# A change to a kernel

A Trainium2 kernel in raw Bass. Each change is traced through the code before it is run; then its result is given, and at the end why.

## The inputs

From the reference program:

~~~python
D_MODEL = 2048
BATCH = 1
SEQ = 256
DEPTH = 1
D_MIX = D_MODEL
HG_DK = 128
HG_DV = 128
HG_WIDTH = D_MIX // 2
HG_HEADS = HG_WIDTH // HG_DV
HG_QK = HG_HEADS * HG_DK
GDN_DK = 128
GDN_DV = 128
GDN_WIDTH = D_MIX - HG_WIDTH
GDN_HEADS = GDN_WIDTH // GDN_DV
GDN_QK = GDN_HEADS * GDN_DK
CONV_K = 4
CHUNK = 64
D_FF = 4 * D_MODEL
N_MOD = 6
EPS = 1e-6
HG_COLS = 2 * HG_QK + 2 * HG_WIDTH
GDN_CONV_CH = 2 * GDN_QK + GDN_WIDTH
GDN_COLS = GDN_CONV_CH + GDN_WIDTH + 2 * GDN_HEADS
IN_COLS = HG_COLS + GDN_COLS
HEAD_DIM = 64
Q_BLOCK = 128
RMS_EPS = 1e-6
MASK_VALUE = -1e30
ALIBI_MAX_EXP = 8.0
FOX_HEADS = 7
NSA_HEADS = 8
NSA_KV_GROUPS = 2
NSA_CMP_LEN = 32
NSA_CMP_STRIDE = 16
NSA_SEL_BLOCK = 64
NSA_TOP_N = 16
NSA_WINDOW = 512
NSA_FORCE_SCORE = 1e4
DIL_CONFIGS = ((128, 1), (512, 4), (2048, 16))
DIL_HEADS_PER_GROUP = 3
DIL_HEADS = DIL_HEADS_PER_GROUP * len(DIL_CONFIGS)
DIFF_HEADS = 4
DIFF_QK_DIM = 64
DIFF_V_DIM = 2 * DIFF_QK_DIM
NSA_KV = NSA_KV_GROUPS * HEAD_DIM
def setup_inputs(seed=0):
    out = dict(first_inputs(seed))
    for name, value in second_inputs(seed + 1).items():
        if name != "x":
            out[name + "_2"] = value
    return out
def setup_inputs(seed=0):
    import zlib
    import numpy as np
    out = dict(_drawn_inputs(seed))
    spreads = {}
    factors = {'post_mix_norm': 3.46,
     'pre_ffn_norm': 3.545,
     'post_ffn_norm': 3.823,
     'hg_norm': 4.441,
     'gdn_norm': 5.573,
     'ada_b_2': 2.953,
     'norm_mix_g_2': 8.0,
     'norm_ffn_g_2': 8.0,
     'fox_f_bias_2': 40.287,
     'nsa_cmp_pos_2': 7.829,
     'diff_lambda_2': 6.421,
     'diff_subln_g_2': 49.244,
     'final_norm_g_2': 21.22}
    for name, (base, spread) in spreads.items():
        noise = np.random.default_rng([zlib.crc32(name.encode()), seed]).standard_normal(out[name].shape)
        drawn = base * np.exp(spread * noise) if base else spread * noise
        out[name] = __import__('jax').numpy.asarray(drawn.astype(out[name].dtype))
    for name, factor in factors.items():
        out[name] = (out[name] * factor).astype(out[name].dtype)
    return out
~~~

## The kernel

This version passes the check below. Parts that the changes do not touch are left out, as marked.

~~~python
from contextlib import ExitStack
import numpy as np
import concourse.bass as bass
from concourse import mybir
ALU = mybir.AluOpType
ACT = mybir.ActivationFunctionType
AX = mybir.AxisListType
F32 = mybir.dt.float32
F32R = mybir.dt.float32r
I32 = mybir.dt.int32
P = 128
SEQ = 256
TT = SEQ // P
D = 2048
KT = D // P
# ... lines 16 to 18 left out
HALVES = 2
TURN = 8
KG = 4
CW = 512
NT = CW // P
HH = 8
LEVELS = [64, 32, 16, 8, 4, 2, 1]
HQ, HF, HI, HG, GQ, GK, GV, GG = range(0, 64, 8)
VEC_PARTS = [("b_ada", 96), ("norms", 82), ("conv", 96), ("b_ada_2", 96), ("norms_2", 49), ("pos", 64)]
VEC_AT = {}
# ... lines 29 to 32 left out
C_PREMIX, C_POSTMIX, C_PREFFN, C_POSTFFN = (VEC_AT["norms"] + 16 * n for n in range(4))
# ... lines 34 to 39 left out
    def __init__(self, sem):
        self.sem, self.n = sem, 0
    def mark(self, ins):
        self.n += 1
        ins.then_inc(self.sem, 1)
        return self.n
# ... lines 46 to 53 left out
    def __init__(self, source, unit, turns, first):
        self.source, self.unit, self.turns, self.first = source, unit, turns, first
        self.by_rows = False
        self.groups = unit * turns
# ... lines 58 to 75 left out
        at = slice(half * rows, (half + 1) * rows)
# ... lines 77 to 92 left out
def level_mask(nc, core, pool, mask, low, n):
    L = LEVELS[n]
# ... lines 95 to 106 left out
ASLOTS = 4
FIRST_ASLOTS = 10
# ... lines 109 to 113 left out
def add_bias(nc, core, which, chunk, chunks, bank=ADA_BANK):
    at, n = NT * chunk, NT * chunks
    bias = (C_BADA, C_BADA2)[which] + at
    sums = ada_column(which, chunk)
# ... lines 118 to 121 left out
    chunks = rows.shape[1]
    parts = rows.rearrange("p c (t g) -> p (c t) g", g=P // FOLD)
    for g in range(P // FOLD):
        ins = nc.tensor.matmul(core.ps[FOLD * g:FOLD * (g + 1), bank, column:column + NT * chunks], core.fold[:],
                               parts[:, :, g], start=True, stop=True, skip_group_check=True)
    return ins
class Ada:
    def __init__(self, ctx, nc, core, parts, turns, slots=ASLOTS, ring=None, acc=None, folded=True, rows=None):
        self.slots, self.landed, self.folded = slots, core.ada_landed[slots], folded
        self.nc, self.core, self.turns = nc, core, turns
        self.parts = [(w.rearrange("(g k p) n -> p g k n", p=P, k=AK), which, chunk0, stride)
                      for w, which, chunk0, stride in parts]
        self.per_turn = len(parts)
# ... lines 135 to 140 left out
        self.acc = acc if acc is not None else sb(f"ada_sums_{self.chunks0}", [P, self.per_turn, 2, CW])
# ... lines 142 to 152 left out
        _, which, chunk0, stride = self.parts[c]
        at, first = next((at, first) for of, first, _, at in self.groups if of == which)
# ... lines 155 to 170 left out
    def multiply(self, dve, i):
        for s in range(self.per_turn * KT):
            self.step(dve, i, s)
    def step(self, dve, i, s):
        nc, core, n = self.nc, self.core, self.per_turn
        c, k = s // KT, s % KT
        which = self.parts[c][1]
# ... lines 178 to 187 left out
        acc = self.acc[:, c, k % 2, :]
# ... lines 189 to 210 left out
        nc, core = self.nc, self.core
        _, which, chunk0, stride = self.parts[c]
# ... lines 213 to 222 left out
        nc, core, chunks = self.nc, self.core, self.turns * self.per_turn
        pe.wait_ge(core.ada_sums_ready, self.chunks0 + chunks)
        for which, first, n, at in self.groups:
# ... lines 226 to 233 left out
        for _, which, chunk0, stride in self.parts:
            for i in range(self.turns):
                add_bias(self.nc, self.core, which, chunk0 + i * stride, 1)
PE_CHUNKS, PE_BANK, TURN_CHUNK = (6, 7), 6, 3
# ... lines 238 to 243 left out
        kt = KG * kg + k
# ... lines 245 to 254 left out
    at, sums = NT * chunk, NT * PE_CHUNKS.index(chunk)
# ... lines 256 to 268 left out
        ins = nc.scalar.activation(core.hT[:, k, :], core.hT[:, k, :], ACT.Identity, bias=core.mod[:, 0, k:k + 1])
# ... lines 270 to 447 left out
LAST_LOADS = 2
# ... lines 449 to 452 left out
    def __init__(self, sems, name, n, roots):
        self.name = name
        self.y_squared, self.y_summed, self.y_scaled, self.x_added, self.x_squared, self.x_summed, self.root, \
            self.x_scaled, self.squares_added = sems
        self.ys, self.sums, self.adds, self.roots, self.tiles = KT * n, n, 8 * n, roots, KT * n
# ... lines 458 to 463 left out
        ins = nc.tensor.matmul(core.ps[:, bank, 0:SEQ], core.ones[:], squares(k), start=(k == 0), stop=(k == KT - 1),
                               skip_group_check=True)
    return ins
class Additions:
    def __init__(self, nc, core, link, squares, ready, points, sum_point):
        self.nc, self.core, self.link, self.squares, self.ready = nc, core, link, squares, ready
        self.points, self.sum_point = points, sum_point
        self.last = max(points)
        self.tiles = points[self.last][0]
    def on_dve(self, dve, i, q):
        if (i, q) not in self.points:
            return
        tiles, additions = self.points[i, q]
        dve.wait_ge(*self.ready(tiles))
        v = self.core.dve
        for to, first, n in additions:
            at = self.squares(to, n)
            v.link(dve, self.nc.vector.tensor_tensor(at, at, self.squares(first, n), ALU.add))
        if (i, q) == self.last:
            dve.sem_inc(self.link.squares_added, 1)
    def wait(self, pe):
        pe.wait_ge(self.link.squares_added, self.link.sums + 1)
class YSquares:
    y_stays = True
    def __init__(self, nc, core, link, squares, points, sum_point):
        self.nc, self.core, self.link = nc, core, link
        self.squares = lambda k: squares(k, 1)[:, 0, :]
        self.added = Additions(nc, core, link, squares, lambda tiles: (link.y_squared, link.ys + tiles), points,
                               sum_point)
        self.summed = self.added.tiles
    def square(self, k, acc):
        self.nc.scalar.activation(self.squares(k), acc, ACT.Square).then_inc(self.link.y_squared, 1)
    def square_last(self, n, acc):
        self.square(KT - NT + n, acc)
    def on_act(self, act, i, q):
        pass
    def on_dve(self, dve, i, q):
        self.added.on_dve(dve, i, q)
# ... lines 502 to 519 left out
class XSquares:
    y_stays = False
    def __init__(self, nc, core, link, at, square_points, sum_points, gained=None, points=None, sum_point=None):
        self.nc, self.core, self.link, self.at, self.gained = nc, core, link, at, gained
        self.square_points, self.sum_points = square_points, sum_points
        self.summed = sum(len(tiles) for tiles in sum_points.values())
        self.added = None
        if points:
            self.added = Additions(nc, core, link, lambda k, n: core.big[:, at + k:at + k + n, :],
                                   lambda tiles: (link.x_squared, link.adds + tiles // 2), points, sum_point)
            self.summed += self.added.tiles
    def squares(self, k):
        return self.core.big[:, self.at + k, :]
    def square(self, n, size=2):
        first = 2 * n
        self.nc.scalar.activation(self.core.big[:, self.at + first:self.at + first + 2 * size, :],
                                  self.core.xT[:, first:first + 2 * size, :], ACT.Square
                                  ).then_inc(self.link.x_squared, size)
    def on_act(self, act, i, q):
        for n, half, evicted in self.square_points.get((i, q), ()):
            act.wait_ge(self.core.free[half], evicted)
            self.square(2 * n)
            if self.gained is not None:
                for k in range(4 * n, 4 * n + 4):
                    self.nc.scalar.activation(self.core.hT[:, k, :], self.core.xT[:, k, :], ACT.Copy,
                                              scale=self.core.cols[:, self.gained + k:self.gained + k + 1])
    def on_dve(self, dve, i, q):
        if self.added:
            self.added.on_dve(dve, i, q)
# ... lines 549 to 560 left out
    def root(self, act):
        pass
    def invert(self, dve):
        pass
    def sum(self, pe, tiles):
# ... lines 566 to 573 stand in the diff
        self.x, self.x0 = x, x0
        sb = lambda name, shape: ctx.enter_context(self.nc.sbuf_tensor(f"{name}_{self.link.name}", shape, F32))
# ... lines 576 to 578 left out
    def sums(self, pe):
        link = self.link
        keep_warm(self.nc, self.core, pe, 8 if self.y is None else 14)
        for k in range(self.x_squares.summed, KT, 2):
            pe.wait_ge(link.x_squared, link.adds + k // 2 + 1)
            ins = self.x_squares.sum(pe, range(k, k + 2))
        ins.then_inc(link.x_summed, 1)
        keep_warm(self.nc, self.core, pe, 14)
# ... lines 587 to 597 left out
    def high(self, act, n):
# ... lines 599 to 603 left out
        nc, core, v = self.nc, self.core, self.core.dve
# ... lines 605 to 613 left out
    def add_y(self, dve):
        if self.y is None:
            return
        nc, core, link, hT = self.nc, self.core, self.link, self.core.hT
# ... lines 618 to 624 stand in the diff
        for n in range(4):
            if n < 3:
                scale_y(n + 1)
            dve.wait_ge(link.y_scaled, link.adds // 2 + n + 1)
            if n == 3:
                dve.sem_inc(core.free[1], NT)
# ... lines 631 to 646 left out
    def low(self, dve, k):
        dve.wait_ge(self.core.x_high, KT * self.x0 + k + 1)
# ... lines 649 to 659 stand in the diff
    halves_of = lambda q: (q % 2, q // 2) if wide else (q // per_chunk, q % per_chunk)
    last_group = [st.unit - 2, st.unit - 1] if wide else [per_chunk - 1, 2 * per_chunk - 1]
    def place(q, k):
        c, group = halves_of(q)
# ... lines 664 to 669 stand in the diff
            "p (s k n) -> p s k n", s=ASLOTS, k=AK)
        ada = Ada(ctx, nc, core, ada, with_ada, ring=ring) if ada else None
        x = ctx.enter_context(nc.sbuf_tensor(f"h_parts_{g0}", [P, depth if wide else KT, 2, SEQ], F32R))
        w = ctx.enter_context(nc.sbuf_tensor(f"weight_parts_{g0}", [P, depth, 2, CW], F32R))
# ... lines 674 to 676 left out
        def loop(eng, first, end):
            if wide or st.turns == 2:
                yield from range(first, end)
            elif first < end:
                with eng.Fori(first, end) as i:
                    yield i
        def x_slot(i, kt):
            return (i * (KG * st.unit // 2) + kt) % depth if wide else kt
# ... lines 685 to 698 stand in the diff
                    step(eng, i, NT * c + nt, acc(c, nt)).then_inc(core.free[c], 1)
        def empty_rest(eng, which, i):
            empty(eng, which, i, chunks - 1)
# ... lines 702 to 707 left out
        def _(act):
            def high_x(n):
                if not wide:
                    tiles = slice(4 * n, 4 * n + 4)
                    nc.scalar.activation(x[:, tiles, 0, :], core.hT[:, tiles, :], ACT.Copy).then_inc(core.x_high, 4)
            def high(i, q):
                fills = st.unit // RING
                for k in range(0, KG, take):
                    act.wait_ge(core.landed[q % RING][k // take], i * (16 * fills) + 16 * ((st.first + q) // RING + 1))
                    c, kt = place(q, k)
                    held = (KG * q + k) % depth
# ... lines 719 to 781 left out
        def _(dve):
            def low_x(n):
                if not wide:
                    tiles = slice(4 * n, 4 * n + 4)
                    dve.wait_ge(core.x_high, KT * x0 + 4 * (n + 1))
                    nc.vector.tensor_tensor(x[:, tiles, 1, :], core.hT[:, tiles, :], x[:, tiles, 0, :].bitcast(F32),
                                            ALU.subtract).then_inc(core.x_low, 4)
            def low(i, q, with_sums):
                for k in range(0, KG, take):
                    c, kt = place(q, k)
                    held = (KG * q + k) % depth
                    dve.wait_ge(core.high_ready, row_tile(i, q, k) + take)
                    if wide and c == 0:
                        at = slice(x_slot(i, kt), x_slot(i, kt) + take)
                        nc.vector.tensor_tensor(x[:, at, 1, :], core.big[:, kt:kt + take, :],
                                                x[:, at, 0, :].bitcast(F32), ALU.subtract)
# ... lines 798 to 809 stand in the diff
                    if leaving:
# ... lines 811 to 816 stand in the diff
                entry.add_y(dve)
                low(0, 0, False)
                entry.invert(dve)
# ... lines 820 to 852 left out
            if leaving:
# ... lines 854 to 863 stand in the diff
                        first, last = kt == 0, kt == tiles_per_turn // 2 - 1
# ... lines 865 to 878 stand in the diff
                        pe.wait_ge(core.used, i * (HALVES * st.unit) + (HALVES * (st.first + q) + k // take + 1))
                        for nt in range(NT):
                            nc.tensor.matmul(accs[nt], w[:, held, 0, cols[nt]], xk[:, 1, :], start=False, stop=False,
                                             skip_group_check=True)
                            ins = nc.tensor.matmul(accs[nt], w[:, held, 1, cols[nt]], xk[:, 0, :], start=False,
                                                   stop=(last and nt % 2 == 1), skip_group_check=True)
# ... lines 885 to 892 stand in the diff
                turn(0)
# ... lines 894 to 902 left out
        if ada:
            @block.gpsimd
            def _(pool):
                if ring is not None:
                    pool.wait_ge(core.x_low, KT * (x0 + 1))
                ada.first_loads(pool)
# ... lines 909 to 915 stand in the diff
    COUNT = 6
    def __init__(self, ctx, nc, uses):
        self.at, self.order = {}, []
        seen = {"act": 0, "dve": 0}
        for name, engine in uses:
            seen[engine] += 1
            self.at[name] = len(self.order)
            self.order.append((engine, seen[engine]))
        self.filled = ctx.enter_context(nc.semaphore("bank_filled"))
        self.emptied = {e: ctx.enter_context(nc.semaphore(f"bank_emptied_{e}")) for e in seen}
    def bank(self, name):
        return self.at[name] % self.COUNT
    def wait_empty(self, pe, name):
        before = self.at[name] - self.COUNT
        if before >= 0:
            engine, n = self.order[before]
# ... lines 932 to 934 left out
class Ring:
    def __init__(self, ctx, nc, name, banks):
        self.banks, self.order, self.at = banks, [], {}
        self.claimed, self.released = {"act": 0, "dve": 0}, {"act": 0, "dve": 0}
        self.filled = ctx.enter_context(nc.semaphore(f"{name}_filled"))
        self.emptied = {e: ctx.enter_context(nc.semaphore(f"{name}_emptied_{e}")) for e in self.claimed}
    def claim(self, pe, name, engine):
        before = len(self.order) - len(self.banks)
# ... lines 943 to 946 left out
        self.at[name] = len(self.order)
# ... lines 948 to 960 left out
class Pace:
    def __init__(self, programs):
        self.slot, self.programs = -1, programs
# ... lines 964 to 976 left out
def phase_in_1(nc, core, w_ada, w_in):
    st = core.streams["in_1"]
    big, ps, hT = core.big, core.ps, core.hT
# ... lines 980 to 986 left out
    f0, x0 = list(core.claimed), core.split_phases
# ... lines 988 to 997 left out
    def place(k):
        return k // 2, k % 2, 2 * (k % 2) + k // 2
    with ExitStack() as ctx:
# ... lines 1001 to 1005 left out
        X = ctx.enter_context(nc.sbuf_tensor("scaled", [P, 2, HH * SEQ], F32))
# ... lines 1007 to 1011 left out
        ada = Ada(ctx, nc, core, [(w_ada, 0, 2 * NT, 1)], LAST, IN_1_ASLOTS, ring,
                  rows=core.mod[:].rearrange("p w n -> p (w n)")[:, 2 * NMOD - LAST * NT * P // FOLD:2 * NMOD].rearrange(
                      "p (c b) -> p c b", c=LAST))
# ... lines 1015 to 1021 left out
        def acc(c, nt):
            return ps[:, 2 * c + nt // 2, (nt % 2) * SEQ:(nt % 2 + 1) * SEQ]
# ... lines 1024 to 1236 left out
            def silu(part, first, slot):
                yield from pace.until(slot)
                act.wait_ge(s["convolved"], part + 1)
                nc.scalar.activation(flat(GQ + part * HH, HH), hT[:, first:first + HH, :].rearrange("p a b -> p (a b)"),
                                     ACT.Silu).then_inc(s["conv_act"], 1)
# ... lines 1242 to 1294 left out
        def _(dve):
# ... lines 1296 to 1345 left out
            def level(l):
                L = P if l == 0 else LEVELS[l - 1]
# ... lines 1348 to 1457 left out
def phase_gdn(nc, core, w_ada):
    big, ps = core.big, core.ps
# ... lines 1460 to 1480 left out
    with ExitStack() as ctx:
# ... lines 1482 to 1484 left out
        sem = lambda n: ctx.enter_context(nc.semaphore(n))
# ... lines 1486 to 1492 left out
        rows = ctx.enter_context(nc.sbuf_tensor("gdn_rows", [HH, 2, SEQ], F32))
# ... lines 1494 to 1502 left out
        ada = Ada(ctx, nc, core, [(w_ada, 0, chunk, 1) for chunk in GDN_CHUNKS], 1)
# ... lines 1504 to 1553 left out
                    ins = nc.scalar.activation(KTOK[:, 4 * n + j, :], quad_ps(("kt", n))[:, j, :], ACT.Copy,
                                               scale=pc[:, 5, 4 * n + j:4 * n + j + 1])
# ... lines 1556 to 1651 left out
                fill(("ks", n), [(quad_ps(("ks", n))[:, j, :], big[:, GK + 4 * n + j, P:SEQ], S[:, 4 * n + j, :],
                                  True, True) for j in range(4)])
# ... lines 1654 to 1677 left out
        def _(dve):
# ... lines 1679 to 1732 left out
                                          quad_ps(("nt", n))).then_inc(banks.emptied["dve"], 1)
# ... lines 1734 to 1771 left out
            for n in range(2):
# ... lines 1773 to 1775 left out
                    ins = nc.vector.scalar_tensor_tensor(out=R[:, HH + h, :], in0=quad_ps(("ks", n))[:, j, :],
                                                         scalar=pc[:, 6, h:h + 1], in1=R[:, HH + h, :],
                                                         op0=ALU.mult, op1=ALU.add)
                ins.then_inc(banks.emptied["dve"], 1)
                dve.wait_ge(banks.emptied["dve"], n_dve[("ks", n)])
                dve.sem_inc(r1_ready, 1)
# ... lines 1782 to 1790 left out
            for n, at in enumerate(quarters):
                dve.wait_ge(v.sem, gated + n)
                dve.wait_ge(rs_ready, n + 1)
                v.mark(nc.vector.tensor_tensor(o[:, at], o[:, at], GB[:, at], ALU.mult))
# ... lines 1795 to 1812 stand in the diff
    def sum(self, pe, tiles):
        for k in tiles:
            for t in range(TT):
                ins = self.nc.tensor.matmul(self.core.ps[:, SUMS_COLUMNS, t:t + 1],
                                            self.squares(k)[:, t * P:(t + 1) * P], self.core.ones[:, 0:1],
                                            start=(k == 0 and t == 0), stop=(k == KT - 1 and t == TT - 1),
                                            skip_group_check=True)
# ... lines 1820 to 1825 left out
def phase_write_out(nc, core, link, x_squares, out):
# ... lines 1827 to 1830 left out
    with ExitStack() as ctx:
        gained, turned, copied_act, copied_dve, stored = (ctx.enter_context(nc.semaphore(n)) for n in (
# ... lines 1833 to 1856 left out
        def _(act):
# ... lines 1858 to 1862 left out
            for n in range(0, NB, 2):
                act.wait_ge(turned, n + 1)
                dst, src, scale = block_of(n)
                nc.scalar.activation(dst, src, ACT.Copy, scale=scale).then_inc(copied_act, 1)
        @block.vector
        def _(dve):
# ... lines 1869 to 1875 left out
            for n in range(1, NB, 2):
                dve.wait_ge(turned, n + 1)
                dst, src, scale = block_of(n)
# ... lines 1879 to 1929 left out
    for piece, part in units:
# ... lines 1931 to 1939 left out
        at, width, _ = IN_2[2 * i + q // 4]
# ... lines 1941 to 1981 left out
    st = core.streams["in_2"]
    g0, x0 = core.split_groups, core.split_phases
    big, ps, tok = core.big, core.ps, tokens(core)
    chunks = [placed(pieces) for _, _, pieces in IN_2]
# ... lines 1986 to 1995 left out
    def row_tile(c, kt):
        return KG * (g0 + 4 * c) + kt
# ... lines 1998 to 2572 left out
class LateHeads:
    BANK = 5
    def __init__(self, nc, core, squared, summed, root, scaled, squares_at, roots_at):
        self.nc, self.core = nc, core
        self.squared, self.summed, self.rooted, self.scaled = squared, summed, root, scaled
        flat = lambda at: core.big[:, at:at + DIFF, :].rearrange("p a b -> p (a b)")
        self.squares, self.roots = flat(squares_at), flat(roots_at)
        self.heads = core.hT[:, KT - DIFF:KT, :].rearrange("p a b -> p (a b)")
    def square(self, act):
        self.nc.scalar.activation(self.squares, self.heads, ACT.Square).then_inc(self.squared, 1)
    def sums(self, pe):
        pe.wait_ge(self.squared, 1)
        for n in range(2):
            self.nc.tensor.matmul(self.core.ps[:, self.BANK + n, :], self.core.ones[:],
                                  self.squares[:, 512 * n:512 * n + 512], start=True, stop=True,
                                  skip_group_check=True).then_inc(self.summed, 1)
# ... lines 2589 to 2613 left out
def build(nc, t, out):
    with ExitStack() as ctx:
        core = Core()
        sb = lambda name, shape, dt=F32: ctx.enter_context(nc.sbuf_tensor(name, shape, dt))
        sem = lambda name: ctx.enter_context(nc.semaphore(name))
        core.ps = ctx.enter_context(nc.psum_tensor("accumulators", [P, 8, 512], F32))
        core.xT = sb("x_t", [P, KT, SEQ])
        core.hT = sb("h_t", [P, KT, SEQ])
        core.big = sb("wide", [P, 64, SEQ])
        core.ring = sb("weights", [P, RING, KG, CW])
        core.rows_ring = core.ring[:].rearrange("p s k n -> p s (k n)").rearrange("p s (k n) -> p s k n", n=2 * CW)
        core.cols = sb("small_vectors", [P, N_VEC])
        core.mod = sb("modulation", [P, 2, NMOD])
        core.c_act = sb("c_act", [P, 2 * KT])
        core.aff = sb("affine", [P, 1, KT])
        core.rs = sb("inv_rms", [P, SEQ])
        core.ident, core.ones = (sb(n, [P, P]) for n in ("ident", "ones"))
        core.pick = sb("pick", [HH, HH, P])
        core.eps, core.one = sb("eps", [P, 1]), sb("one", [P, 1])
        core.fold = sb("fold", [P, FOLD])
        core.used = sem("weights_used")
        core.landed = [[sem(f"weights_landed_{s}_half_{h}") for h in range(HALVES)] for s in range(RING)]
        core.free = [sem("low_accumulators_free"), sem("high_accumulators_free")]
        core.tile_ready, core.relu_steps = sem("tile_ready"), sem("relu_steps")
        core.act, core.dve, core.pool = (Chain(sem(f"{n}_steps")) for n in ("scalar", "vector", "pool"))
        core.x_high, core.x_low, core.high_ready, core.low_ready, core.parts_used = (
# ... lines 2640 to 2645 stand in the diff
        core.scaled = sem("input_scaled")
        core.ada_landed = {n: [sem(f"ada_landed_{n}_{s}") for s in range(n)] for n in (IN_1_ASLOTS, ASLOTS, FIRST_ASLOTS)}
        core.ada_landed_n = {IN_1_ASLOTS: 0, ASLOTS: 0, FIRST_ASLOTS: 0}
        core.ada_steps, core.ada_sums_ready, core.ada_sums_taken = (
            sem(f"ada_{n}") for n in ("steps", "sums_ready", "sums_taken"))
# ... lines 2651 to 2653 left out
        gate, up = (t[n][0].rearrange("(g k p) n -> p g k n", p=P, k=KG) for n in ("ffn_w_gate_2", "ffn_w_up_2"))
        w_ada, w_ada_2 = t["w_ada"][0], t["ada_w_2"][0]
# ... lines 2656 to 2671 left out
        def into_squared(dst, squares):
            def step(eng, i, tile, acc):
                k = i * (2 * NT) + tile
                squares.square(k, acc)
                return nc.scalar.activation(dst[:, k, :], acc, ACT.Copy)
            return step
        def add_to_x(gate):
            def step(eng, i, tile, acc):
                k = i * (2 * NT) + tile
                x = core.xT[:, bass.ds(k, 1), :].rearrange("p a b -> p (a b)")
# ... lines 2682 to 2693 stand in the diff
        core.up_mask = for_mixing("up_mask", [P, len(LEVELS), P])
        core.gates = for_mixing("gates", [HH, 2 * SEQ])
# ... lines 2696 to 2704 left out
        links = [sem(n) for n in ("y_squared", "y_summed", "y_scaled", "x_added", "x_squared", "x_summed", "root",
                                  "x_scaled", "squares_added")]
        after_out_1, after_ff_2, after_out_2, after_down = (Link(links, name, n, roots) for n, (name, roots) in enumerate((
            ("after_out_1", 0), ("after_ff_2", 2), ("after_out_2", 4), ("after_down", 5))))
# ... lines 2709 to 2725 stand in the diff
        evicted = lambda half, turns: NT + core.claimed[half] + NT * turns
        x_squares = XSquares(nc, core, after_out_2, 0,
                             {(0, 6): [(0, 0, evicted(0, 1))], (1, 2): [(1, 1, evicted(1, 1))],
                              (1, 6): [(2, 0, evicted(0, 2))]},
                             {}, points={(1, 4): (8, [(0, 4, 4)]), (1, 7): (12, [(0, 8, 4), (0, 2, 2), (0, 1, 1)])},
# ... lines 2731 to 2745 stand in the diff
          "c_2", "ada_w_2", "ada_b_2", "norm_mix_g_2", "norm_ffn_g_2", "w_in_2", "fox_f_bias_2", "nsa_cmp_w1_2",
# ... lines 2747 to 2760 left out
~~~

## The check

Each version is built for the chip and then run in the instruction-level simulator with its race detector on. The run must end, and the outputs must be finite and agree with the reference within bounds. A version can fail by a data race, a semaphore race, a deadlock, NaN or inf, wrong values, a read of memory that it has not written, or a refusal by the build. The simulator fills memory that was never written with NaN and refuses most reads of bytes that still belong to an earlier tile. The race detector takes semaphore waits and drains, with what follows from them, as order. Queue order serves between TensorE's matmuls and transposes, except in the row-tile case below; on another engine it does not order a compute instruction's write after an earlier compute instruction's read, whatever the distance. It also counts as data races, when nothing orders them, two engines on one PSUM bank and 32-partition quadrant, reads included; two matmuls from different row tiles of one tiling mode into one bank and quadrant; and two Pool instructions in which different Q7 cores both read or both write the same 16 partitions, the cores being counted from each operand's start partition. A wait on an engine's compute instruction covers its earlier compute instructions. Most reads of SBUF or PSUM bytes last written under another tensor's name are refused, padding included.

## Change 1, to the kernel above

~~~diff
--- before.py
+++ after.py
@@ -566,8 +566,8 @@
         return sum_tiles(self.nc, self.core, pe, SUMS_X, self.squares, tiles)
 class Entry:
     def __init__(self, nc, core, link, gain, which, shift, scale, x_squares, y_squares=None, y=None, y_gain=None,
-                 y_gate=None):
-        self.nc, self.core, self.link = nc, core, link
+                 y_gate=None, last_y=None):
+        self.nc, self.core, self.link, self.last_y = nc, core, link, last_y
         self.gain, self.which, self.shift, self.scale = gain, which, shift, scale
         self.x_squares, self.y_squares, self.y, self.y_gain, self.y_gate = x_squares, y_squares, y, y_gain, y_gate
     def allocate(self, ctx, x, x0):
@@ -618,7 +618,7 @@
         def scale_y(n):
             y = self.y[:, 4 * n:4 * n + 4, :]
             if n == 3:
-                y = core.ps[:, 2:4, :].rearrange("p b (a t) -> p (b a) t", t=SEQ)
+                y = self.last_y
             nc.vector.tensor_tensor(hT[:, 4 * n:4 * n + 4, :], y, bcast(self.rs[:], 4), ALU.mult
                                     ).then_inc(link.y_scaled, 1)
         scale_y(0)
@@ -649,11 +649,109 @@
         self.nc.vector.scalar_tensor_tensor(out=self.x[:, k, 1, :], in0=self.core.hT[:, k, :],
                                             scalar=self.shift_of(k), in1=self.x[:, k, 0, :].bitcast(F32),
                                             op0=ALU.add, op1=ALU.subtract).then_inc(self.core.x_low, 1)
-def phase_split_product(nc, core, name, following, chunk_steps, ada=None, ada_turns=None, entry=None, leaving=None, late=None):
+class Eviction:
+    def __init__(self, nc, core, c):
+        self.nc, self.core, self.c = nc, core, c
+    def begin(self, tile_done, main, rest, rests0, chunks):
+        self.tile_done, self.main, self.rest = tile_done, main, rest
+        self.rests0, self.chunks, self.free0 = rests0, chunks, self.core.claimed[self.c]
+    def take_rest(self, act, i, nt, to):
+        self.tile_done(act, i, self.c, nt)
+        self.nc.scalar.activation(to, self.rest(nt), ACT.Copy).then_inc(self.core.rests_out, 1)
+    def add_main(self, dve, i, nt, to):
+        dve.wait_ge(self.core.rests_out, i * (self.chunks * NT) + (self.rests0 + NT * self.c + nt + 1))
+        self.nc.vector.tensor_tensor(to, self.main(self.c, nt), to, ALU.add).then_inc(self.core.free[self.c], 1)
+    def wait_added(self, eng, i, nt):
+        eng.wait_ge(self.core.free[self.c], i * NT + (self.free0 + NT + nt + 1))
+class SquaredEviction(Eviction):
+    def __init__(self, nc, core, c, dst, squares):
+        super().__init__(nc, core, c)
+        self.dst, self.squares = dst, squares
+    def on_act(self, act, i):
+        first = i * (2 * NT) + NT * self.c
+        for nt in range(NT):
+            self.take_rest(act, i, nt, self.dst[:, first + nt, :])
+        for nt in range(NT):
+            self.wait_added(act, i, nt)
+            self.squares.square(first + nt, self.dst[:, first + nt, :])
+    def on_dve(self, dve, i):
+        for nt in range(NT):
+            self.add_main(dve, i, nt, self.dst[:, i * (2 * NT) + NT * self.c + nt, :])
+class ReluEviction(Eviction):
+    def __init__(self, nc, core, c, sums):
+        super().__init__(nc, core, c)
+        self.sums = sums
+    def on_act(self, act, i):
+        nc, core = self.nc, self.core
+        for nt in range(NT):
+            self.take_rest(act, i, nt, self.sums[:, nt, :])
+        for nt in range(NT):
+            self.wait_added(act, i, nt)
+            nc.scalar.activation(self.sums[:, nt, :], self.sums[:, nt, :], ACT.Relu).then_inc(core.relu_steps, 1)
+        for nt in range(NT):
+            tile = NT * self.c + nt
+            act.wait_ge(core.relu_steps, i * (2 * NT) + (tile + 1))
+            nc.scalar.activation(core.big[:, bass.ds(i * (2 * NT) + tile, 1), :], self.sums[:, nt, :].unsqueeze(1),
+                                 ACT.Square)
+    def on_dve(self, dve, i):
+        for nt in range(NT):
+            self.add_main(dve, i, nt, self.sums[:, nt, :])
+class EvictionToX(Eviction):
+    def __init__(self, nc, core, c, gate):
+        super().__init__(nc, core, c)
+        self.gate = gate
+    def add_to_x(self, i, nt, part):
+        k = i * (2 * NT) + NT * self.c + nt
+        return self.nc.vector.scalar_tensor_tensor(out=self.core.xT[:, k, :], in0=part,
+                                                   scalar=self.core.mod[:, 1, k + self.gate:k + self.gate + 1],
+                                                   in1=self.core.xT[:, k, :], op0=ALU.mult, op1=ALU.add)
+    def on_act(self, act, i):
+        pass
+    def on_dve(self, dve, i):
+        v = self.core.dve
+        for nt in range(NT):
+            self.tile_done(dve, i, self.c, nt)
+            v.mark(self.add_to_x(i, nt, self.main(self.c, nt)))
+        for nt in range(NT):
+            dve.wait_ge(v.sem, v.n - NT + nt + 1)
+            self.add_to_x(i, nt, self.rest(nt)).then_inc(self.core.free[self.c], 1)
+class GateEviction(Eviction):
+    def __init__(self, nc, core, gate, gate_ready, gate_used):
+        super().__init__(nc, core, 0)
+        self.gate, self.gate_ready, self.gate_used = gate, gate_ready, gate_used
+    def on_act(self, act, i):
+        for nt in range(NT):
+            act.wait_ge(self.gate_used, i * NT + (nt + 1))
+            self.take_rest(act, i, nt, self.gate[:, nt, :])
+        for nt in range(NT):
+            self.wait_added(act, i, nt)
+            self.nc.scalar.activation(self.gate[:, nt, :], self.gate[:, nt, :], ACT.Silu).then_inc(self.gate_ready, 1)
+    def on_dve(self, dve, i):
+        for nt in range(NT):
+            self.add_main(dve, i, nt, self.gate[:, nt, :])
+class UpEviction(Eviction):
+    def __init__(self, nc, core, sums, gate, gate_ready, gate_used):
+        super().__init__(nc, core, 1)
+        self.sums, self.gate, self.gate_ready, self.gate_used = sums, gate, gate_ready, gate_used
+    def on_act(self, act, i):
+        for nt in range(NT):
+            act.wait_ge(self.gate_used, i * NT + (nt + 1))
+            self.take_rest(act, i, nt, self.sums[:, nt, :])
+    def on_dve(self, dve, i):
+        for nt in range(NT):
+            self.add_main(dve, i, nt, self.sums[:, nt, :])
+        for nt in range(NT):
+            self.wait_added(dve, i, nt)
+            dve.wait_ge(self.gate_ready, i * NT + (nt + 1))
+            self.nc.vector.tensor_tensor(self.core.big[:, bass.ds(i * NT + nt, 1), :],
+                                         self.sums[:, nt, :].unsqueeze(1), self.gate[:, nt, :].unsqueeze(1), ALU.mult
+                                         ).then_inc(self.gate_used, 1)
+def phase_split_product(nc, core, name, following, last_step, evictions=None, ada=None, ada_turns=None, entry=None,
+                        leaving=None, late=None):
     st = core.streams[name]
     tr0, f0 = core.tiles_ready_n, list(core.claimed)
     g0, x0 = core.split_groups, core.split_phases
-    chunks = len(chunk_steps)
+    chunks = 2
     per_chunk = st.unit // chunks
     tiles_per_turn = KG * st.unit
     wide = per_chunk > 4
@@ -664,6 +762,7 @@
         return c, KG * group + k
     depth = 2 * KG
     take = depth // KG
+    signals = 1 if wide else NT - 1
     with ExitStack() as ctx:
         with_ada = (ada_turns or st.turns) if ada else 0
         ring = None if wide else core.hT[:].rearrange("p a b -> p (a b)").rearrange(
@@ -685,14 +784,28 @@
         def row_tile(i, q, k):
             return i * tiles_per_turn + (KG * (g0 + q) + k)
         def acc(c, nt):
+            if not wide:
+                return core.ps[:, nt, 0:SEQ]
             return core.ps[:, 2 * c + nt // 2, (nt % 2) * SEQ:(nt % 2 + 1) * SEQ]
+        def rest(nt):
+            return core.ps[:, nt, SEQ:2 * SEQ]
+        def with_rests(i, c):
+            return not wide and not (leaving and isinstance(i, int) and i == st.turns - 1 and c == chunks - 1)
         def tile_done(eng, i, c, nt):
-            if nt < 2:
-                eng.wait_ge(core.tile_ready, i * chunks + (tr0 + c + 1))
+            if nt < (2 if wide else NT - 1):
+                eng.wait_ge(core.tile_ready, i * (chunks * signals) + (tr0 + c * signals + (1 if wide else nt + 1)))
             else:
                 eng.wait_ge(core.parts_used, row_tile(i, last_group[c] + 1, 0))
+        for e in evictions or ():
+            e.begin(tile_done, acc, rest, core.rests_n, chunks)
         def empty(eng, which, i, c):
-            on, step = chunk_steps[c]
+            if with_rests(i, c):
+                if which == "act":
+                    evictions[c].on_act(eng, i)
+                else:
+                    evictions[c].on_dve(eng, i)
+                return
+            on, step = last_step
             if on == which:
                 for nt in range(NT):
                     tile_done(eng, i, c, nt)
@@ -798,12 +911,15 @@
                     ins = nc.vector.tensor_tensor(w[:, held:held + take, 1, :], core.ring[:, q % RING, k:k + take, :],
                                                   w[:, held:held + take, 0, :].bitcast(F32), ALU.subtract)
                     ins.then_inc(core.used, 1)
-                    start = 4 if entry and isinstance(i, int) and i == 0 else 1
-                    if with_sums and start <= q < st.unit - 1:
-                        n, slots, at = (ada.per_turn * KT, KG * (st.unit - 1 - start) // take,
-                                        (KG * (q - start) + k) // take)
-                        for s in range(n * at // slots, n * (at + 1) // slots):
-                            ada.step(dve, i, s)
+                    if wide or q != last_group[0] + 1:
+                        sums(i, q, k, with_sums)
+            def sums(i, q, k, with_sums):
+                start = 4 if entry and isinstance(i, int) and i == 0 else 1
+                if with_sums and start <= q < st.unit - 1:
+                    n, slots, at = (ada.per_turn * KT, KG * (st.unit - 1 - start) // take,
+                                    (KG * (q - start) + k) // take)
+                    for s in range(n * at // slots, n * (at + 1) // slots):
+                        ada.step(dve, i, s)
             def turn(i, with_sums, first=1):
                 for q in range(first, st.unit):
                     low(i, q, with_sums)
@@ -811,6 +927,9 @@
                         leaving.on_dve(dve, i, q)
                     if q == last_group[0] + 1:
                         empty(dve, "dve", i, 0)
+                        if not wide:
+                            for k in range(0, KG, take):
+                                sums(i, q, k, with_sums)
             done, last = 0, st.turns - 1
             if entry:
                 entry.factors(dve)
@@ -854,10 +973,59 @@
                 leaving.invert(dve)
         @block.tensor
         def _(pe):
+            def parts_ready(i, q, k):
+                c, kt = place(q, k)
+                if entry:
+                    if c == 0 and isinstance(i, int) and i == 0:
+                        pe.wait_ge(core.x_low, KT * x0 + kt + 1)
+                elif c == 0 and k == 0:
+                    pe.wait_ge(core.x_low, KT * x0 + 4 * (kt // 4 + 1))
+                pe.wait_ge(core.high_ready, row_tile(i, q, k) + 1)
+            def group(i, q):
+                c = q // per_chunk
+                two = with_rests(i, c)
+                by_tiles = q in last_group or (q in (0, per_chunk) and not (isinstance(i, int) and i + q == 0))
+                every_k, every_nt = list(range(KG)), list(range(NT))
+                batches = [(every_k, [nt]) for nt in every_nt] if by_tiles else [([k], every_nt) for k in every_k]
+                for n, (ks, nts) in enumerate(batches):
+                    for k in ks:
+                        kt, held = place(q, k)[1], (KG * q + k) % depth
+                        if n == 0 or not by_tiles:
+                            parts_ready(i, q, k)
+                        for nt in nts:
+                            if kt == 0:
+                                if isinstance(i, int) and i + c == 0:
+                                    pe.wait_ge(core.free[0], f0[0] + NT)
+                                pe.wait_ge(core.free[1 - c], i * NT + (f0[1 - c] + NT * c + nt + 1))
+                            high = w[:, held, 0, nt * P:(nt + 1) * P]
+                            if two:
+                                nc.tensor.matmul(core.ps[:, nt, :], high, x[:, kt].rearrange("p a t -> p (a t)"),
+                                                 start=(kt == 0), stop=False, skip_group_check=True)
+                            else:
+                                for part in range(2):
+                                    nc.tensor.matmul(acc(c, nt), high, x[:, kt, part, :], start=(kt == 0 and part == 0),
+                                                     stop=False, skip_group_check=True)
+                    for k in ks:
+                        kt, held = place(q, k)[1], (KG * q + k) % depth
+                        if n == 0 or not by_tiles:
+                            pe.wait_ge(core.used, i * (HALVES * st.unit) + (HALVES * (st.first + q) + k // take + 1))
+                        for nt in nts:
+                            ins = nc.tensor.matmul(rest(nt) if two else acc(c, nt), w[:, held, 1, nt * P:(nt + 1) * P],
+                                                   x[:, kt, 0, :], start=False, stop=(kt == KT - 1),
+                                                   skip_group_check=True)
+                            if nt == NT - 1:
+                                ins.then_inc(core.parts_used, 1)
+                            elif kt == KT - 1:
+                                ins.then_inc(core.tile_ready, 1)
             def turn(i):
                 for q in range(st.unit):
                     if leaving:
                         leaving.on_pe(pe, i, q)
+                    if not wide:
+                        group(i, q)
+                        if late and i == 0 and q == 0:
+                            late.sums(pe)
+                        continue
                     for k in range(KG):
                         c, kt = place(q, k)
                         accs = [acc(c, nt) for nt in range(NT)]
@@ -865,14 +1033,12 @@
                         cols = [slice(nt * P, (nt + 1) * P) for nt in range(NT)]
                         held = (KG * q + k) % depth
                         xk = x[:, x_slot(i, kt)]
-                        if entry:
-                            if c == 0 and isinstance(i, int) and i == 0:
-                                pe.wait_ge(core.x_low, KT * x0 + kt + 1)
-                        elif not wide and c == 0 and k == 0:
-                            pe.wait_ge(core.x_low, KT * x0 + 4 * (kt // 4 + 1))
                         pe.wait_ge(core.high_ready, row_tile(i, q, k) + 1)
                         for nt in range(NT):
                             if first and nt % 2 == 0:
+                                if i == 0:
+                                    pe.wait_ge(core.free[1 - c], f0[1 - c] + NT)
+                                    pe.wait_ge(core.free[c], f0[c] + NT)
                                 pe.wait_ge(core.free[c], i * NT + (f0[c] + nt + 2))
                             nc.tensor.matmul(accs[nt], w[:, held, 0, cols[nt]], xk[:, 0, :],
                                              start=(first and nt % 2 == 0), stop=False, skip_group_check=True)
@@ -885,8 +1051,6 @@
                             if last and nt == 1:
                                 ins.then_inc(core.tile_ready, 1)
                         ins.then_inc(core.parts_used, 1)
-                    if late and i == 0 and q == 0:
-                        late.sums(pe)
             done = 0
             if entry:
                 entry.sums(pe)
@@ -909,7 +1073,9 @@
                 ada.other_loads(pool)
     core.split_groups += st.groups
     core.split_phases += 0 if wide else 1
-    core.tiles_ready_n += chunks * st.turns
+    core.tiles_ready_n += chunks * signals * st.turns
+    if not wide:
+        core.rests_n += NT * (chunks * st.turns - (1 if leaving else 0))
     for c in range(chunks):
         core.claimed[c] += NT * st.turns
 class Banks:
@@ -1795,18 +1961,13 @@
             dve.wait_ge(v.sem, v.n)
             ada.add_biases(dve)
 def phase_swiglu(nc, core, entry, w_ada_2):
-    f0 = list(core.claimed)
     with ExitStack() as ctx:
-        gate = ctx.enter_context(nc.sbuf_tensor("gate", [P, NT, SEQ], F32))
-        def silu(act, i, nt, acc):
-            act.wait_ge(core.free[1], i * NT + (f0[1] + nt + 1))
-            return nc.scalar.activation(gate[:, nt, :], acc, ACT.Silu)
-        def multiply(dve, i, tile, acc):
-            nt = tile - NT
-            dve.wait_ge(core.free[0], i * NT + (f0[0] + NT + nt + 1))
-            return nc.vector.tensor_tensor(core.big[:, bass.ds(i * NT + nt, 1), :], acc.unsqueeze(1),
-                                           gate[:, nt, :].unsqueeze(1), ALU.mult)
-        phase_split_product(nc, core, "gate_up", "down", [("act", silu), ("dve", multiply)],
+        gate, sums = (ctx.enter_context(nc.sbuf_tensor(n, [P, NT, SEQ], F32)) for n in ("gate", "up_sums"))
+        gate_ready, gate_used = (ctx.enter_context(nc.semaphore(n)) for n in ("gate_ready", "gate_used"))
+        nc.vector.sem_inc(gate_used, NT)
+        phase_split_product(nc, core, "gate_up", "down", None,
+                            [GateEviction(nc, core, gate, gate_ready, gate_used),
+                             UpEviction(nc, core, sums, gate, gate_ready, gate_used)],
                             ada=[(w_ada_2, 1, 20, 1)], ada_turns=4, entry=entry)
 SUMS_COLUMNS = 7
 class ColumnSquares(XSquares):
@@ -2640,6 +2801,7 @@
             sem(n) for n in ("x_high_ready", "x_low_ready", "high_ready", "low_ready", "parts_used"))
         core.split_groups, core.split_phases = 0, 0
         core.tiles_ready_n, core.claimed = 0, [0, 0]
+        core.rests_out, core.rests_n = sem("rests_out"), 0
         core.ada_chunks, core.ada_folded = 0, 0
         core.ada_folds = sem("ada_folds")
         core.norm_sems = [sem(n) for n in ("squares_ready", "sums_ready", "root_ready")]
@@ -2682,12 +2844,6 @@
                 return nc.vector.scalar_tensor_tensor(out=x, in0=acc, scalar=core.mod[:, 1, bass.ds(k + gate, 1)],
                                                       in1=x, op0=ALU.mult, op1=ALU.add)
             return step
-        def square_relu(eng, i, tile, acc):
-            nc.scalar.activation(acc, acc, ACT.Relu).then_inc(core.relu_steps, 1)
-            eng.wait_ge(core.relu_steps, i * (2 * NT) + (tile + 1))
-            return nc.scalar.activation(core.big[:, bass.ds(i * (2 * NT) + tile, 1), :], acc.unsqueeze(1), ACT.Square)
-        def on(engine, step):
-            return [(engine, step)] * 2
         mixing = ctx.enter_context(ExitStack())
         for_mixing = lambda name, shape: mixing.enter_context(nc.sbuf_tensor(name, shape, F32))
         core.lb = for_mixing("lower_bounds", [P, 2, HH])
@@ -2709,17 +2865,20 @@
         y = core.big[:, KT:2 * KT, :]
         y_squares = YSquares(nc, core, after_out_1, lambda k, n: core.big[:, k:k + n, :],
                              {(1, 3): (8, [(0, 4, 4)]), (1, 6): (12, [(0, 8, 4), (0, 2, 2), (0, 1, 1)])}, (1, 7))
-        phase_split_product(nc, core, "out_1", "ff_1", on("act", into_squared(y, y_squares)),
-                            ada=[(w_ada, 0, 18, 1)], leaving=y_squares)
+        phase_split_product(nc, core, "out_1", "ff_1", ("act", into_squared(y, y_squares)),
+                            [SquaredEviction(nc, core, c, y, y_squares) for c in range(2)], ada=[(w_ada, 0, 18, 1)], leaving=y_squares)
         entry = Entry(nc, core, after_out_1, C_PREFFN, 0, 3 * KT, 4 * KT, XSquares(nc, core, after_out_1, 0, {}, {}),
-                      y_squares, y, C_POSTMIX, 2 * KT)
-        phase_split_product(nc, core, "ff_1", "ff_2", on("act", square_relu), ada=[(w_ada_2, 1, 0, 1)], entry=entry)
+                      y_squares, y, C_POSTMIX, 2 * KT, core.ps[:, 0:4, 0:SEQ])
+        with ExitStack() as ff_ctx:
+            sums = ff_ctx.enter_context(nc.sbuf_tensor("ff_sums", [P, NT, SEQ], F32))
+            phase_split_product(nc, core, "ff_1", "ff_2", None, [ReluEviction(nc, core, c, sums) for c in range(2)],
+                                ada=[(w_ada_2, 1, 0, 1)], entry=entry)
         y_squares = YSquares(nc, core, after_ff_2, lambda k, n: core.hT[:, 8 + k:8 + k + n, :] if k < 8 else
                              core.big[:, k - 8:k - 8 + n, :], {(1, 5): (8, [(0, 4, 4), (0, 2, 2), (0, 1, 1)])}, (1, 8))
-        phase_split_product(nc, core, "ff_2", "in_2", on("act", into_squared(core.hT, y_squares)),
+        phase_split_product(nc, core, "ff_2", "in_2", ("act", into_squared(core.hT, y_squares)),
                             ada=[(w_ada, 0, 20, 2), (w_ada, 0, 21, 2), (w_ada_2, 1, 8, 2), (w_ada_2, 1, 9, 2)], leaving=y_squares)
         entry = Entry(nc, core, after_ff_2, C_MIX2, 1, 0, KT, XSquares(nc, core, after_ff_2, 0, {}, {}), y_squares,
-                      core.hT, C_POSTFFN, 5 * KT)
+                      core.hT, C_POSTFFN, 5 * KT, core.ps[:, 2:4, :].rearrange("p b (a t) -> p (b a) t", t=SEQ))
         with ExitStack() as mix_ctx:
             mix = mixer_memory(nc, core, mix_ctx)
             phase_mixer(nc, core, entry, mix, t, w_ada_2)
@@ -2731,15 +2890,15 @@
                              sum_point=("last", 0))
         late = LateHeads(nc, core, *(sem(f"late_heads_{n}") for n in ("squared", "summed", "root", "scaled")),
                          T_DILQ, T_DILK)
-        phase_split_product(nc, core, "out_2", "gate_up", on("dve", add_to_x(2 * KT)),
-                            leaving=x_squares, late=late)
+        phase_split_product(nc, core, "out_2", "gate_up", ("dve", add_to_x(2 * KT)),
+                            [EvictionToX(nc, core, c, 2 * KT) for c in range(2)], leaving=x_squares, late=late)
         phase_swiglu(nc, core, Entry(nc, core, after_out_2, C_FFN2, 1, 3 * KT, 4 * KT, x_squares), w_ada_2)
         x_squares = ColumnSquares(nc, core, after_down, 44,
                                   {(1, 4): [(0, 0, evicted(0, 1))], (1, 6): [(1, 1, evicted(1, 1))],
                                    ("last", 0): [(2, 0, evicted(0, 2))]},
                                   {("last", 0): range(8, 12)}, C_FINAL,
                                   {(1, 8): (8, [(0, 4, 4), (0, 2, 2), (0, 1, 1)])}, (1, 10))
-        phase_split_product(nc, core, "down", None, on("dve", add_to_x(5 * KT)), leaving=x_squares)
+        phase_split_product(nc, core, "down", None, ("dve", add_to_x(5 * KT)), leaving=x_squares)
         phase_write_out(nc, core, after_down, x_squares, out)
 INPUTS = ["x", "c", "w_ada", "b_ada", "pre_mix_norm", "post_mix_norm", "pre_ffn_norm", "post_ffn_norm", "w_in",
           "hg_lb_logits", "hg_norm", "gdn_conv_w", "gdn_a_log", "gdn_dt_bias", "gdn_norm", "w_out", "w_ff1", "w_ff2",
~~~

### Trace

**Step 1, the hunks in order.**
- Entry: new `last_y`, replacing the fixed slice `core.ps[:, 2:4, :]` in `scale_y(3)`.
- New classes `Eviction`, `SquaredEviction`, `ReluEviction`, `EvictionToX`, `GateEviction`, `UpEviction`. They touch `core.rests_out`, `core.free`, `relu_steps`, `gate_ready`, `gate_used`.
- `phase_split_product`: `chunks = 2`; `signals` is 3 when not wide; `acc` becomes bank nt columns 0:256 and `rest` columns 256:512 of the same bank; `tile_done` and `empty` altered.
- DVE `sums` moved after `empty` in group `last_group[0] + 1`.
- PE: new `parts_ready` and `group`; the wide path gets waits on both `free` semaphores.
- Counters: `tiles_ready_n` and the new `rests_n`.
- `phase_swiglu`: `gate`, `up_sums` and two semaphores.
- `build`: `rests_out`, `rests_n`, `ff_sums`, new call arguments.

**Step 2, last_y.** After out_1 the last chunk is evicted without rests, so its tiles lie in `core.ps[:, nt, 0:SEQ]`, nt 0 to 3. The entry for ff_1 is given `core.ps[:, 0:4, 0:SEQ]`, shape [128, 4, 256]. After ff_2, which is wide, chunk 1 sits in banks 2 and 3, and that entry is given the old slice. Both agree with `acc`. The bank used by `keep_warm` is in a line left out.

**Step 3, tile signals.** In a non-wide chunk the last group is by tiles: batch nt runs its four k and at `kt == KT - 1` increments `tile_ready` for nt 0, 1, 2, and `parts_used` for nt 3. For i = 0, c = 0 the waits are tr0+1, tr0+2, tr0+3, then `parts_used` at `row_tile(0, 4, 0)`, which is 16 row tiles past the phase's base. For c = 1 they are tr0+4 to tr0+6. For i = 1 the offset is 6. `tiles_ready_n += 2 * 3 * turns` closes the count.

**Step 4, does PE overwrite a bank still being read?** At kt 0, PE waits `core.free[1 - c]` at `i * NT + (f0[1 - c] + NT * c + nt + 1)`. With `free` starting NT ahead of `claimed`, c = 1, i = 0 asks f0[0]+4+nt+1: tile nt of chunk 0 emptied. c = 0, i = 1 asks f0[1]+4+nt+1: tile nt of chunk 1 in turn 0. In `add_main` the DVE reads only after `rests_out` from ACT on the same tile, so its increment of `free` covers both readers of the bank. ACT and DVE are ordered on the bank too, as the Trainium skill's PSUM page demands of any two engines on one bank and quadrant. Eviction works on bank nt while PE works on another one.

**Step 5, accumulation bits.** With rests, the first matmul writes all 512 columns of bank nt with `start=(kt == 0)`. The low-part product then goes to columns 256:512 with `start=False` and adds where the bit is set. The PSUM page says the clear covers the whole bank, and no second group starts there before the bank is emptied. Without rests, only `part == 0` starts. Both are sound, and a 512-column fp32 output fits one bank.

**Step 6, reuse of `ff_sums`.** Is ACT's next `take_rest` into `sums[:, nt]` ordered after its earlier Square reading that tile? Later ACT `high` instructions signal `high_ready`; PE waits for these before finishing the next chunk, and `tile_done` waits on PE. A wait covers earlier ACT instructions, so a path exists provided groups of `high` follow the eviction, whose placement is among the left-out lines. Relu to Square is closed by `relu_steps`, and the DVE add to Relu by `wait_added`.

**Step 7, `rests_out` against `rests_n`.** The only increment printed is in `take_rest`: `.then_inc(core.rests_out, 1)`. The target is `i * (self.chunks * NT) + (self.rests0 + NT * self.c + nt + 1)`, with `rests0` taken from `core.rests_n` at `e.begin`.
- out_1: two turns, with a leaving link. `rests_n += 4 * (2 * 2 - 1)` = 12. Actual: `SquaredEviction.on_act` for (0,0), (0,1), (1,0), four each, 12. They agree.
- ff_1: 8192 columns at 1024 a turn gives 8 turns, no leaving. `rests_n` gains 64; ACT makes 64. Both reach 76.
- ff_2: wide, so no addition and no take.
- out_2: 2048 rows are 16 tiles, per_chunk 4, so not wide; two turns, leaving. `rests_n` gains 12 and becomes 88. What increments `rests_out` here?

**Step 8, out_2's evictions.** They are `EvictionToX`. Its `on_act` is `pass`; its `on_dve` adds `self.main(...)` with `v.mark`, waits on `v.sem`, then adds `self.rest(nt)` with an increment of `core.free[self.c]`. It never calls `take_rest`. So out_2 raises `rests_out` by 0 while the counter rises by 12. The last chunk goes through `last_step`, which increments `free` only. Actual stays 76 against 88.

**Step 9, the consequence in gate_up.** gate_up is not wide (per_chunk 4), and `begin` gives `rests0` = 88. At i = 0, c = 0, `GateEviction.on_act` waits `gate_used` at 1 to 4, which the initial `sem_inc(gate_used, NT)` meets, and takes four rests: 77, 78, 79, 80. It then stops in `wait_added` for `free[0]` to reach free0 + 5. The DVE's `add_main` for nt 0 waits `rests_out` >= 0 + 88 + 0 + 0 + 1 = 89, and only this add would raise `free[0]`. ACT cannot go on to the Up chunk, which would supply 81 to 84 and still fall short. PE waits for `free[0]` at kt 0 of chunk 1. All three stop on every schedule. The absolute size of ff_1's share does not matter: the deficit is 12 whatever its turn count.

**Step 10, remaining places.** `EvictionToX` itself orders main before rest through `v.sem`, and `xT` and PSUM operands are one PSUM input each. `UpEviction` guards `up_sums` and `gate` by `gate_used`, which is raised after the multiply. In down, the wide PE path at i 0 waits on both `free` semaphores, which is right for the changed banks. None of these comes before gate_up's stop.

**Step 11, weighing.** The certain fault is the unmatched `rests_n` addition in out_2: the first DVE wait of gate_up's eviction asks for 89 where the signals stop at 80. A possible race in left-out lines (`keep_warm`, the place of ACT's eviction) is not shown by any printed line. The forecast is that the run stops in gate_up with ACT, DVE and PE waiting on each other.

Verdict before the run: it deadlocks (chance of passing: 3 in 100).

### Result

The version deadlocked.

~~~text
DeadlockException: Deadlock detected!
simulate(): machine quiescent with 48 timeline(s) still parked — deadlock:
  core 0 I-24585: parked on SemWait { wait: SyncWait { sync_type: semaphore, id: 105, ant_name: Some("low_accumulators_free"), wait_mode: sem_ge_imm, wait_value: Some(93), wait_reg: None }, receive_overhead_ns: 8 }
  core 0 I-24951: parked on SemWait { wait: SyncWait { sync_type: semaphore, id: 117, ant_name: Some("rests_out"), wait_mode: sem_ge_imm, wait_value: Some(89), wait_reg: None }, receive_overhead_ns: 7 }
  core 0 I-25736: parked on SemWait { wait: SyncWait { sync_type: semaphore, id: 105, ant_name: Some("low_accumulators_free"), wait_mode: sem_ge_imm, wait_value: Some(93), wait_reg: None }, receive_overhead_ns: 29 }
[cut]
~~~

## Trying a fix

Step 7 and step 8 found this fault. `rests_out` is parked at 89, which is 88 + 1, because `core.rests_n` counted 12 for out_2, where `EvictionToX` takes no rests. Both `low_accumulators_free` waits at 93 need that stopped addition; the message is cut after them. Only phases that signal may count.

~~~diff
--- before.py
+++ after.py
@@ -1075,5 +1075,5 @@
     core.split_phases += 0 if wide else 1
     core.tiles_ready_n += chunks * signals * st.turns
-    if not wide:
+    if not wide and not isinstance(evictions[0], EvictionToX):
         core.rests_n += NT * (chunks * st.turns - (1 if leaving else 0))
     for c in range(chunks):
~~~

gate_up now begins with `rests0` at 76, so its first addition asks for 77, which the first `take_rest` supplies; the counts of out_1, ff_1 and gate_up stay as they were. Every phase that is not wide is given `evictions`, so the index is safe. No memory or semaphore is added. The remaining risk is a fault in the gate_up loop or in down, which the stop hid; the printed waits on `gate_used`, `gate_ready` and `free` look closed. Chance of passing: 84 in 100.

The patched version passed the check.

The run confirms the repaired count: gate_up and down finish, and no second fault shows. It does not test the forecast's reading of each wait singly, and the patched version was not run on a chip. The patch cures the fault: it only stops booking signals that out_2 never sends, and gives up no wait, overlap or part of the change. It tests for `EvictionToX` by name, so another subclass that skips `take_rest` would need the same care.

## Why change 1 failed

The rule that decides is that the increments issued must be able to reach a wait's target. It comes from the code, where `begin` stores the booked `core.rests_n` as `rests0` and `add_main` waits for a target counted from it. The Trainium skill's page on debugging hangs lists unsatisfiable semaphore waits as a cause, so a chip would hang too (not run). Before the change there was no `rests_out`: in ff_1, out_2 and gate_up each chunk was emptied straight from PSUM by its step, and each step's instruction raised `core.free[c]`, which `core.claimed` books in full.

The trace in hindsight. The cause was reached, in steps 7 to 9, and step 8 decided it. The booked total of 88 rests on ff_1's 8 turns, inferred from 8192 columns at 1024 a turn because the line that sets the turns is left out; the message bears it out. One sentence of step 10 is false: it says that none of its places comes before gate_up's stop, but `EvictionToX` runs in out_2, which comes before gate_up. The verdict does not depend on it. Step 6 rested on the unseen place of ACT's eviction, and step 2 left `keep_warm` open. The pass of the patched version settles both for the checker only, since the patch leaves those lines alone. The trace named no second fault, and the run showed none.

To carry over. When a change keeps a running count of a semaphore's increments on the host side, compare for each phase and each subclass the booked number with the increments it issues, above all where a subclass never calls the method that increments. A total booked too high can leave a later wait unreachable. A total booked too low can let a later wait pass early, which is a fault where nothing else orders the work that it guards.
